# A change to a kernel

A Trainium2 kernel in Tile. Each change is traced through the code before it is run; then its result is given, and at the end why.

## The inputs

From the reference program:

~~~python
D_MODEL = 1024
BATCH = 1
SEQ = 2048
DEPTH = 1
HEAD_DIM = 64
FOX_HEADS = D_MODEL // (2 * HEAD_DIM)
FOX_WIDTH = FOX_HEADS * HEAD_DIM
MLA_HEADS = D_MODEL // (2 * HEAD_DIM)
MLA_NOPE_DIM = 64
MLA_ROPE_DIM = 32
MLA_QK_DIM = MLA_NOPE_DIM + MLA_ROPE_DIM
MLA_V_DIM = 64
MLA_WIDTH = MLA_HEADS * MLA_V_DIM
MIX_WIDTH = FOX_WIDTH + MLA_WIDTH
Q_LORA_RANK = 3 * D_MODEL // 8
KV_LORA_RANK = D_MODEL // 4
D_FF = 4 * D_MODEL
BLOCK_Q = 128
ROPE_THETA = 10000.0
EPS = 1e-6
OFF_FQ = 0
OFF_FK = OFF_FQ + FOX_WIDTH
OFF_FV = OFF_FK + FOX_WIDTH
OFF_FF = OFF_FV + FOX_WIDTH
OFF_CQ = OFF_FF + FOX_HEADS
OFF_CKV = OFF_CQ + Q_LORA_RANK
OFF_KR = OFF_CKV + KV_LORA_RANK
IN_COLS = OFF_KR + MLA_ROPE_DIM
kernel_name = "hymba_fox_mla_hybrid_block"
_drawn_inputs = setup_inputs
def setup_inputs(seed: int = 0) -> dict:
    key = jax.random.key(seed)
    ks = jax.random.split(key, 16)
    f32 = jnp.float32
    def w(k, shape, fan_in):
        return jax.random.normal(k, shape, f32) * (fan_in ** -0.5)
    def gain(k, shape):
        return 1.0 + 0.02 * jax.random.normal(k, shape, f32)
    x = jax.random.normal(ks[0], (BATCH, SEQ, D_MODEL), f32)
    offsets = jax.random.randint(ks[1], (BATCH, 1), 0, 64, dtype=jnp.int32)
    positions = jnp.arange(SEQ, dtype=jnp.int32)[None, :] + offsets
    return {
        "x": x,
        "positions": positions,
        "attn_norm_g": gain(ks[2], (DEPTH, D_MODEL)),
        "w_in": w(ks[3], (DEPTH, D_MODEL, IN_COLS), D_MODEL),
        "b_forget": 3.0 + 0.5 * jax.random.normal(ks[4], (DEPTH, FOX_HEADS), f32),
        "q_norm_g": gain(ks[5], (DEPTH, Q_LORA_RANK)),
        "w_uq": w(ks[6], (DEPTH, Q_LORA_RANK, MLA_HEADS * MLA_QK_DIM), Q_LORA_RANK),
        "kv_norm_g": gain(ks[7], (DEPTH, KV_LORA_RANK)),
        "w_ukv": w(ks[8], (DEPTH, KV_LORA_RANK, MLA_HEADS * (MLA_NOPE_DIM + MLA_V_DIM)), KV_LORA_RANK),
        "fox_out_g": gain(ks[9], (DEPTH, FOX_WIDTH)),
        "mla_out_g": gain(ks[10], (DEPTH, MLA_WIDTH)),
        "w_o": w(ks[11], (DEPTH, MIX_WIDTH, D_MODEL), MIX_WIDTH),
        "mlp_norm_g": gain(ks[12], (DEPTH, D_MODEL)),
        "w_up": w(ks[13], (DEPTH, D_MODEL, D_FF), D_MODEL),
        "w_down": w(ks[14], (DEPTH, D_FF, D_MODEL), D_FF),
        "final_norm_g": gain(ks[15], (D_MODEL,)),
    }
def setup_inputs(seed=0):
    import zlib
    import numpy as np
    out = dict(_drawn_inputs(seed))
    spreads = {}
    factors = {'q_norm_g': 4.874,
     'kv_norm_g': 3.222,
     'fox_out_g': 5.255,
     'mla_out_g': 5.031,
     'mlp_norm_g': 3.81,
     'final_norm_g': 2.856}
    for name, (base, spread) in spreads.items():
        noise = np.random.default_rng([zlib.crc32(name.encode()), seed]).standard_normal(out[name].shape)
        drawn = base * np.exp(spread * noise) if base else spread * noise
        out[name] = __import__('jax').numpy.asarray(drawn.astype(out[name].dtype))
    for name, factor in factors.items():
        out[name] = (out[name] * factor).astype(out[name].dtype)
    return out
~~~

## The kernel

This version passes the check below. Parts that the changes do not touch are left out, as marked.

~~~python
import math
from contextlib import ExitStack
import concourse.bass as bass
import concourse.tile as tile
from concourse import mybir
from concourse._compat import with_exitstack
F32 = mybir.dt.float32
F32R = mybir.dt.float32r
BF16 = mybir.dt.bfloat16
I32 = mybir.dt.int32
AF = mybir.ActivationFunctionType
ALU = mybir.AluOpType
AX = mybir.AxisListType
PSUM = bass.MemoryType.PSUM
DRAM = bass.MemoryType.DRAM
P = 128
D = 1024
S = 2048
NT = S // P
KD = D // P
HD = 64
H = 8
ROPE = 32
QKD = 96
RQ = 384
RKV = 256
# ... lines 27 to 29 left out
NC = FF // FC
OFF_FQ, OFF_FK, OFF_FV, OFF_FF, OFF_CQ, OFF_CKV, OFF_KR = 0, 512, 1024, 1536, 1544, 1928, 2184
# ... lines 32 to 35 left out
def f32v(ap):
    return ap.bitcast(F32)
@with_exitstack
def block_kernel(ctx, tc, x, positions, attn_norm_g, w_in, b_forget, q_norm_g, w_uq, kv_norm_g, w_ukv,
# ... lines 40 to 45 left out
    cst = ctx.enter_context(tc.tile_pool(name="cst", bufs=1))
    sml = ctx.enter_context(tc.tile_pool(name="sml", bufs=4))
    drm = ctx.enter_context(tc.tile_pool(name="drm", bufs=1, space=DRAM))
    def scratch(name, shape):
        return drm.tile(shape, F32, name=name)
    ident = cst.tile([P, P], F32, name="ident")
# ... lines 52 to 54 left out
    maskb = cst.tile([P, P], BF16, name="maskb")
    mhalf = cst.tile([P, 16], F32, name="mhalf")
    nc.vector.memset(mhalf, -0.5)
    onecol = cst.tile([P, 1], F32, name="onecol")
    nc.vector.memset(onecol, 1.0)
    def bcast(pool, src, n, name):
        t = pool.tile([P, n], F32, name=name)
        nc.sync.dma_start(t, src.broadcast_to([P, n]))
        return t
    def rstd(ssq, n, w=1):
        v = sml.tile([P, 4], F32, name="rs_v")[:, 0:w]
        nc.vector.tensor_scalar(v, ssq, 1.0 / n, EPS, ALU.mult, ALU.add)
        y = sml.tile([P, 4], F32, name="rs_y")[:, 0:w]
        nc.gpsimd.tensor_tensor(y, v, mhalf[:, 0:w], ALU.pow)
        t = sml.tile([P, 4], F32, name="rs_t")[:, 0:w]
        nc.vector.tensor_tensor(t, y, y, ALU.mult)
        nc.vector.tensor_tensor(t, t, v, ALU.mult)
        nc.vector.tensor_scalar(t, t, -0.5, 1.5, ALU.mult, ALU.add)
        r = sml.tile([P, 4], F32, name="rs_r")[:, 0:w]
        nc.vector.tensor_tensor(r, y, t, ALU.mult)
        return r
    def split_ps(hi, lo, ps, scale=None):
        if scale is None:
            nc.scalar.activation(hi, ps, AF.Copy)
            nc.vector.tensor_tensor(lo, ps, f32v(hi), ALU.subtract)
        else:
            nc.scalar.activation(hi, ps, AF.Copy, scale=scale)
            nc.vector.scalar_tensor_tensor(lo, ps, scale, f32v(hi), ALU.mult, ALU.subtract)
    def split_w(hi, lo, raw, eng="pool"):
        if eng == "pool":
            nc.gpsimd.tensor_scalar(hi, raw, 1.0, 1.0, ALU.mult, ALU.mult)
        else:
# ... lines 87 to 94 stand in the diff
        while True:
            due = [w for w in waiting if all_ or w[0] <= 0]
            if not due:
                return
            waiting.remove(due[0])
            due[0][1]()
    def mm3(ps, lhs, rhs, nk):
        for k in range(nk):
            lh, ll = lhs(k)
            rh, rl = rhs(k)
            nc.tensor.matmul(ps, lh, rh, start=(k == 0), stop=False)
            nc.tensor.matmul(ps, lh, rl, start=False, stop=False)
            nc.tensor.matmul(ps, ll, rh, start=False, stop=(k == nk - 1))
        for w in waiting:
# ... lines 109 to 116 stand in the diff
    fk = [scratch(f"fk{i}", [H, HD, S]) for i in range(2)]
    fv = scratch("fv", [S, H, 2 * HD])
    fb = scratch("fb", [2, P, P])
    krd = [scratch(f"krd{i}", [4, P, P]) for i in range(2)]
    mq = [scratch(f"mq{i}", [H, HD, S]) for i in range(2)]
    mr = [scratch(f"mr{i}", [2, P, S]) for i in range(2)]
    mk = [scratch(f"mk{i}", [H, HD, S]) for i in range(2)]
    mv = scratch("mv", [S, H, 2 * HD])
    mixT = scratch("mixT", [D, S])
    x2d = scratch("x2d", [S, D])
    xd = scratch("xd", [2, 10, P, 4, 4 * P])
    y0 = scratch("y0", [1024, D])
# ... lines 129 to 140 stand in the diff
            self.held[id(t)] = t, n
            return t
        def put(self, *tiles):
            for t in tiles:
                self.free.append(self.held.pop(id(t))[1])
        def ring(self, shape, dt=F32R):
# ... lines 147 to 153 stand in the diff
        s = slice(512 * parts[0], 512 * (parts[-1] + 1))
        tt = slice(4 * parts[0], 4 * (parts[-1] + 1))
        if kind == "fox":
            if a is not None:
                ld(f32v(a[0:HD, s]), fq[0][h, :, s])
                ld(f32v(a[HD:P, s]), fq[1][h, :, s])
                ld(f32v(b[0:HD, s]), fk[0][h, :, s])
                ld(f32v(b[HD:P, s]), fk[0][h, :, s])
                ld(f32v(c[0:HD, s]), fq[0][h, :, s])
                ld(f32v(d[0:HD, s]), fk[1][h, :, s])
        else:
            g, j = divmod(h, 4)
            for q, k, i2 in ((a, b, 0), (c, d, 1)):
                ld(f32v(q[0:HD, s]), mq[i2][h, :, s])
                ld(f32v(q[HD:QKD, s]), mr[i2][g, j * ROPE:(j + 1) * ROPE, s])
                ld(f32v(k[0:HD, s]), mk[i2][h, :, s])
                ld(f32v(k[HD:QKD, s]).rearrange("r (t k) -> r t k", k=P),
                   krd[i2].rearrange("g (t r) k -> r (g t) k", r=ROPE)[:, tt])
        if v is not None:
            load_v(kind, h, v, tt)
    def load_v(kind, h, v, tt):
        nc.sync.dma_start(f32v(v[:, tt]), (fv if kind == "fox" else mv).rearrange("(t p) h d -> h p t d", p=P)[h, :, tt])
    def load_decay(h, c, d):
        nc.gpsimd.memset(f32v(c[HD:HD + 2]), 1.0)
        nc.sync.dma_start(f32v(d[HD:HD + 2, :]).rearrange("i (t k) -> i t k", k=P),
                          fb.rearrange("i (t h) k -> h i t k", h=H)[h])
    def passes(kind, a, b, c, d):
# ... lines 181 to 217 stand in the diff
                src = ang
                for c in TWO_PI_PARTS:
                    nc.vector.scalar_tensor_tensor(r, n, -c, src, ALU.mult, ALU.add)
                    src = r
                if quarter:
                    nc.vector.tensor_scalar(r, r, math.pi / 2, None, ALU.add)
                nc.vector.tensor_scalar(r, r, 3.1415925, -3.1415925, ALU.min, ALU.max)
# ... lines 225 to 409 stand in the diff
                nc.vector.tensor_tensor(rt[:, :, 0:16], pq[:, :, 16:32], tb(sinm[:, t, 0:16]), ALU.mult)
                nc.vector.tensor_tensor(rt[:, :, 16:32], pq[:, :, 0:16], tb(sinm[:, t, 16:32]), ALU.mult)
                nc.gpsimd.tensor_tensor(ro, ro, rt, ALU.add)
                def turn(i=i, ro=ro):
                    for q in range(2):
                        nc.tensor.transpose(pr[:, q, tk(i)], ro[:, 4 * q:4 * q + 4].rearrange("p h r -> p (h r)"), ident)
# ... lines 416 to 468 stand in the diff
        place = [room[0][:, i] for i in range(4)] + [t[:, i] for t in room[1:] for i in range(2)]
        turns, due = [0], []
        pss = es.enter_context(tc.tile_pool(name="pss", bufs=2, space=PSUM))
        pspt = es.enter_context(tc.tile_pool(name="pspt", bufs=4, space=PSUM))
        def load_head(kind, h):
            if (kind, h) == ("fox", 0):
                tiles = first
                s8.put(*first)
            else:
                tiles = [big([P, S]) for _ in range(4)]
            v = big([P, NT, 2 * HD])
# ... lines 480 to 497 left out
        def score_steps(head, qb, st):
            ops, _ = head
# ... lines 500 to 505 left out
            def step(j, c):
                t = QB * qb + j
                k0, k1 = cuts(t)[c]
# ... lines 509 to 523 left out
                src = ps[:, 0:nb, 0:wb]
# ... lines 525 to 529 left out
            def norm(j):
# ... lines 531 to 542 left out
                for c, (k0, k1) in enumerate(cuts(QB * qb + j)):
                    pr = st["p"][j][c][1][:, 0:k1 - k0]
# ... lines 545 to 549 left out
        def value_steps(head, row0, qb, st):
# ... lines 551 to 554 left out
            def step(kt):
# ... lines 556 to 558 left out
                for j in range(j0, QB):
                    k0, prob = [p for p in st["p"][j] if p[0] <= kt * P][-1]
# ... lines 561 to 564 left out
                hi, lo = place[2 * n], place[2 * n + 1]
# ... lines 566 to 568 left out
            def product(kt):
# ... lines 570 to 572 left out
                if kt == 0:
                    st["o"] = pspt.tile([P, 512], F32, name="ps_t")
                hi, lo, o0 = parts.pop(kt)
# ... lines 576 to 587 left out
        def prepare_wo(half):
            raw = s8.get([P, 2, D], F32)
            for k2 in (2 * half, 2 * half + 1):
                nc.sync.dma_start(raw, w_o[2 * k2 * P:(2 * k2 + 2) * P, :].rearrange("(k p) d -> p k d", p=P))
                wh, wl = s8.get([P, 2, D]), s8.get([P, 2, D])
# ... lines 593 to 606 left out
        queue, heads, wo, at, at_v = [], {}, [], 0, 0
        def add(when, f):
            queue.append((when, len(queue), f))
        for n, (kind, h, qb) in enumerate(order):
# ... lines 611 to 625 left out
            b = max(at + SLACK, at_v)
            for kt in range(QB * qb + QB):
                add(b, lambda i=kt, u=unit: u["v"][i][0]())
                add(b + BEHIND, lambda i=kt, u=unit: u["v"][i][1]())
                b += min(QB, QB * qb + QB - kt)
            at_v = b
            if (kind, qb) == ("fox", 3) and h == H - 1:
                add(b + 9, lambda: prepare_wo(1))
            if (kind, qb) == ("mla", 1) and h == H - 1:
                add(at, lambda: prepare_wo(0))
        for _, _, f in sorted(queue, key=lambda q: q[:2]):
# ... lines 637 to 664 stand in the diff
        mt = s4.get([P, KD, P], F32)
        nc.sync.dma_start(mt, mixT.rearrange("(k p) s -> p k s", p=P)[:, :, tk(t)])
        sq = s4.get([P, KD, P], F32)
        nc.scalar.activation(sq, mt, AF.Square)
        nc.gpsimd.tensor_tensor(sq[:, 0::2], sq[:, 0::2], sq[:, 1::2], ALU.add)
        nc.gpsimd.tensor_tensor(sq[:, 0::4], sq[:, 0::4], sq[:, 2::4], ALU.add)
        mh, ml = s4.get([P, KD, P]), s4.get([P, KD, P])
        nc.scalar.activation(mh, mt, AF.Copy)
        nc.vector.tensor_tensor(ml, mt, f32v(mh), ALU.subtract)
        s4.put(mt)
        st = [mh, ml]
        def stats():
            pr = bank2()
# ... lines 678 to 687 left out
    def turn(b, j, ha, hb):
        ta, tb = bank2(), bank2()
        for h, tp in ((hb, tb), (ha, ta)):
# ... lines 691 to 741 left out
        raws = wraw[s]
# ... lines 743 to 758 left out
        st = cur.pop()
# ... lines 760 to 762 left out
        xt = s4.get([P, D], F32)
# ... lines 764 to 774 left out
        nc.scalar.activation(hn, xt, AF.Square, accum_out=ssq2[:, t:t + 1])
# ... lines 776 to 795 left out
    draw, dn, held = ([{} for _ in range(2 * NC)] for _ in range(3))
# ... lines 797 to 870 left out
    junk = pz.tile([P, 512], BF16, name="junk2")
# ... lines 872 to 875 left out
        i, half, right = ((1, 0, 0), (4, 1, 0), (6, 0, 1))[n]
# ... lines 877 to 898 left out
    uv = cc2 = None
# ... lines 900 to 906 left out
        hold5 = None
        for i, (qa, qb) in enumerate(ORDER):
# ... lines 909 to 933 left out
            def result(q, a, n):
                g = cc2[:, n]
                nc.vector.tensor_tensor(g, a, ps, ALU.add)
                nc.vector.scalar_tensor_tensor(g, g, 0.0, g, ALU.max, ALU.mult)
                pend.append(lambda b=b, c=c: out_store(b, c, q, g))
# ... lines 939 to 988 left out
    def tadd(a, b_, eng=None):
# ... lines 990 to 1009 left out
        def store():
            nc.sync.dma_start(out[rs, :], t[0])
            s4.put(t[0])
# ... lines 1013 to 1042 left out
        for i, (qa, qb) in enumerate(ORDER):
# ... lines 1044 to 1111 left out
def kernel(**inputs):
# ... lines 1113 to 1119 left out
    for name, a in host.items():
        arrays[f"in_{name}"] = a
        args.append(nc.dram_tensor(f"in_{name}", a.shape, mybir.dt.from_np(a.dtype), kind="ExternalInput").ap())
    args.append(nc.dram_tensor("out_0", (1, S, D), F32, kind="ExternalOutput").ap())
# ... lines 1124 to 1127 left out
~~~

## The check

Each version is built for the chip and then run in the instruction-level simulator with its race detector on. The run must end, and the outputs must be finite and agree with the reference within bounds. A version can fail by a data race, a semaphore race, a deadlock, NaN or inf, wrong values, a read of memory that it has not written, or a refusal by the build. The simulator fills memory that was never written with NaN and refuses most reads of bytes that still belong to an earlier tile. Tile gives a tile its slot at its first write; tiles of one tag take their slots in the order in which the code first writes them, while other ready work may be reordered; a deadlock over slots is found when the kernel is built.

## Change 1, to the kernel above

~~~diff
--- before.py
+++ after.py
@@ -87,8 +87,7 @@
             nc.scalar.activation(hi, raw, AF.Copy)
         nc.vector.tensor_tensor(lo, raw, f32v(hi), ALU.subtract)
     waiting = []
-    WB = 3
-    DEFER_X, DEFER_C = 2, 3
+    DEFER_C = 3
     def later(n, f):
         waiting.append([n, f])
     def flush(all_=True):
@@ -109,8 +108,6 @@
             w[0] -= 1
     def opd(w, sl=slice(None)):
         return lambda k: (w[0][:, k, sl], w[1][:, k, sl])
-    def opd4(w, sl=slice(None)):
-        return lambda k: (w[0][k // 4][:, k % 4, sl], w[1][k // 4][:, k % 4, sl])
     def tk(i):
         return slice(i * P, (i + 1) * P)
     fq = [scratch(f"fq{i}", [H, HD, S]) for i in range(2)]
@@ -129,12 +126,8 @@
     gd = scratch("gd", [2, NC, 4, P, 2, 512])
     class Slots:
         def __init__(self, name, n):
-            self.name, self.free, self.held, self.pools = name, [], {}, []
-            self.add(n)
-        def add(self, n):
-            n0 = len(self.pools)
-            self.pools += [ctx.enter_context(tc.tile_pool(name=f"{self.name}{n0 + i}", bufs=1)) for i in range(n)]
-            self.free += range(n0, n0 + n)
+            self.name, self.free, self.held = name, list(range(n)), {}
+            self.pools = [ctx.enter_context(tc.tile_pool(name=f"{name}{i}", bufs=1)) for i in range(n)]
         def get(self, shape, dt=F32R):
             n = self.free.pop(0)
             t = self.pools[n].tile(shape, dt, name=f"{self.name}_{n}")
@@ -147,7 +140,6 @@
             t = self.get(shape, dt)
             self.put(t)
             return t
-    s8 = Slots("big", 8)
     def load_parts(kind, h, tiles, parts):
         a, b, c, d, v = tiles
         ld = nc.sync.dma_start
@@ -181,37 +173,66 @@
         if kind == "fox":
             return [(a, b, P), (c, d, HD + 2)]
         return [(a, b, QKD), (a, d, QKD), (c, b, QKD)]
+    ORDER = [("A11", "B11"), ("A12", "B21"), ("S1", "T1"), ("S2", "T2"), ("A22", "T4"), ("S3", "T3"), ("S4", "B22")]
+    COMB = {"S1": ("A21", "A22", ALU.add, "A22"), "S3": ("A11", "A21", ALU.subtract, "A21"),
+            "S2": ("S1", "A11", ALU.subtract, "A11"), "S4": ("A12", "S2", ALU.subtract, "A12"),
+            "T1": ("B12", "B11", ALU.subtract, "B11"), "T3": ("B22", "B12", ALU.subtract, "B12"),
+            "T2": ("B22", "T1", ALU.subtract, "B22"), "T4": ("B21", "T2", ALU.subtract, "B21")}
+    def split(slots, shape, raw, eng=None):
+        hi, lo = slots.get(shape), slots.get(shape)
+        split_to(hi, lo, raw, eng)
+        return hi, lo
+    def split_to(hi, lo, raw, eng=None):
+        nc.scalar.activation(hi, raw, AF.Copy)
+        (eng or nc.vector).tensor_tensor(lo, raw, f32v(hi), ALU.subtract)
+    def combine(raws, q, eng=None, place=None):
+        a, b, op, old = COMB[q]
+        t = raws[old] if place is None else place
+        (eng or nc.gpsimd).tensor_tensor(t, raws[a], raws[b], op)
+        raws[q] = raws.pop(old) if place is None else place
+    s8, s4 = Slots("big", 16), Slots("mid", 18)
+    big = s8.ring
+    def mid(shape, dt=F32):
+        return s4.ring(shape, dt)
     with ExitStack() as es:
         pa = es.enter_context(tc.tile_pool(name="pa", bufs=1))
-        pw = es.enter_context(tc.tile_pool(name="pw", bufs=2))
-        pst = es.enter_context(tc.tile_pool(name="pst", bufs=2))
-        ptp = es.enter_context(tc.tile_pool(name="ptp", bufs=2, space=PSUM))
-        pmm = es.enter_context(tc.tile_pool(name="pmm", bufs=4, space=PSUM))
+        pps = es.enter_context(tc.tile_pool(name="pps", bufs=4, space=PSUM))
+        def bank2():
+            return pps.tile([P, 2, 512], F32, name="mm")
         def load_x(t):
-            xt = pst.tile([P, D], F32, name="xt")
-            nc.sync.dma_start(xt, x[t * P:(t + 1) * P, :])
+            xt = mid([P, D])
+            nc.sync.dma_start(xt, x[tk(t), :])
             return xt
+        def load_g_att():
+            g = s4.get([P, D], F32)
+            nc.sync.dma_start(g, attn_norm_g.broadcast_to([P, D]))
+            return g
         xts = [load_x(0)]
-        g_att = bcast(pa, attn_norm_g, D, "g_att")
-        cc = pa.tile([P, 3 * P + 16], F32, name="cc")
-        nc.sync.dma_start(cc, consts[:, P:])
-        cum_u = cc[:, 0:P]
-        cum_x = cc[:, P:2 * P]
-        inv_freq = cc[:, 3 * P:]
-        nc.vector.tensor_copy(maskb, cc[:, 2 * P:3 * P])
-        cos2 = pa.tile([P, NT, ROPE], F32, name="cos2")
-        sinm = pa.tile([P, NT, ROPE], F32, name="sinm")
+        g_att = load_g_att()
+        misc = s4.get([P, 1024], F32)
+        rope = s4.get([P, 2, NT, ROPE], F32)
+        cos2, sinm = rope[:, 0], rope[:, 1]
+        cum_u, cum_x, inv_freq = misc[:, 0:P], misc[:, P:2 * P], misc[:, 2 * P:2 * P + 16]
+        g_q, g_kv, b_f = misc[:, 272:272 + RQ], misc[:, 656:656 + RKV], misc[:, 912:912 + H]
         krf = pa.tile([P, NT, 40], F32, name="krf")
-        def rope_tables(pool):
-            pos_i = pool.tile([P, NT], I32, name="pos_i")
+        junk = pa.tile([P, D], BF16, name="junk")
+        def load_constants():
+            nc.sync.dma_start(misc[:, 0:2 * P], consts[:, P:3 * P])
+            nc.sync.dma_start(inv_freq, consts[:, 4 * P:])
+            for t, src in ((g_q, q_norm_g), (g_kv, kv_norm_g), (b_f, b_forget)):
+                nc.sync.dma_start(t, src.broadcast_to([P, t.shape[1]]))
+            m = mid([P, P])
+            nc.sync.dma_start(m, consts[:, 3 * P:4 * P])
+            nc.vector.tensor_copy(maskb, m)
+        def rope_tables():
+            pos_i = pa.tile([P, NT], I32, name="pos_i")
             nc.sync.dma_start(pos_i, positions.rearrange("b (t p) -> p (b t)", p=P))
-            pos = pool.tile([P, NT], F32, name="pos")
+            pos = pa.tile([P, NT], F32, name="pos")
             nc.vector.tensor_copy(pos, pos_i)
-            ang = pool.tile([P, NT, 16], F32, name="ang")
+            tmp = s4.get([P, 3, NT, 16], F32)
+            ang, n, r = tmp[:, 0], tmp[:, 1], tmp[:, 2]
             nc.vector.tensor_tensor(ang, pos.unsqueeze(2).broadcast_to([P, NT, 16]),
                                     inv_freq.unsqueeze(1).broadcast_to([P, NT, 16]), ALU.mult)
-            n = pool.tile([P, NT, 16], F32, name="rope_n")
-            r = pool.tile([P, NT, 16], F32, name="rope_r")
             for quarter in (0, 1):
                 nc.vector.tensor_scalar(n, ang, 1.0 / (2 * math.pi), 0.25 * quarter, ALU.mult, ALU.add)
                 nc.vector.tensor_scalar(n, n, RND, -RND, ALU.add, ALU.add)
@@ -225,185 +246,96 @@
                 dst = cos2 if quarter else sinm
                 nc.scalar.activation(dst[:, :, 16:32], r, AF.Sin)
                 nc.vector.tensor_scalar(dst[:, :, 0:16], dst[:, :, 16:32], 1.0 if quarter else -1.0, None, ALU.mult)
-        g_q = bcast(pa, q_norm_g, RQ, "g_q")
-        g_kv = bcast(pa, kv_norm_g, RKV, "g_kv")
-        b_f = bcast(pa, b_forget, H, "b_f")
-        junk = pa.tile([P, D], F32, name="junk")
-        def prep(g):
-            hi, lo = ([s8.get([P, 4, 512]) for _ in range(2)] for _ in range(2))
-            for i in range(4):
-                t = 4 * g + i
-                xt = xts.pop() if xts else load_x(t)
-                ssq = sml.tile([P, 1], F32, name="ssq")
-                nc.scalar.activation(junk, xt, AF.Square, accum_out=ssq)
-                r = rstd(ssq, D)
-                nc.vector.scalar_tensor_tensor(xt, xt, r, g_att, ALU.mult, ALU.mult)
-                def turn(i=i, xt=xt):
-                    tp = ptp.tile([P, KD, P], F32, name="tp")
-                    for k in range(KD):
-                        nc.tensor.transpose(tp[:, k], xt[:, tk(k)], ident)
-                    for n in range(2):
-                        split_ps(hi[n][:, :, tk(i)], lo[n][:, :, tk(i)], tp[:, 4 * n:4 * n + 4])
-                if g == 0:
-                    turn()
-                else:
-                    later(DEFER_X * (i + 1), turn)
-            return hi, lo
-        def load_w(n, nk, src):
-            parts = []
-            step = max(1, 1024 // n)
-            for p0 in range(0, nk, 4):
-                p1 = min(nk, p0 + 4)
-                hi = pw.tile([P, p1 - p0, n], F32R, name="w_hi", bufs=WB)
-                lo = pw.tile([P, p1 - p0, n], F32R, name="w_lo", bufs=WB)
-                parts.append((hi, lo))
-                for k0 in range(p0, p1, step):
-                    k1 = min(p1, k0 + step)
-                    raw = pw.tile([P, k1 - k0, n], F32, name="w_raw", bufs=3)
-                    for c0, ap in src(k0, k1):
-                        if len(ap.shape) == 4:
-                            for k in range(k1 - k0):
-                                d = raw[:, k, :].rearrange("p (h d) -> p h d", d=ap.shape[3])
-                                nc.sync.dma_start(d, ap[:, k])
-                        else:
-                            nc.sync.dma_start(raw[:, :, c0:c0 + ap.shape[2]], ap)
-                    split_w(hi[:, k0 - p0:k1 - p0], lo[:, k0 - p0:k1 - p0], raw)
-            return parts
-        def wop(w, sl=slice(None)):
-            return lambda k: (w[k // 4][0][:, k % 4, sl], w[k // 4][1][:, k % 4, sl])
+            s4.put(tmp)
+        def prep_operands(X, j):
+            for n in range(2):
+                X[f"B{n + 1}{j + 1}"] = [s8.get([P, 4, 512]) for _ in range(2)]
+        def prep(X, t):
+            j, i = t // 4 % 2, t % 4
+            xt = xts.pop() if xts else load_x(t)
+            ssq = sml.tile([P, 1], F32, name="ssq")
+            nc.scalar.activation(junk, xt, AF.Square, accum_out=ssq)
+            nc.vector.scalar_tensor_tensor(xt, xt, rstd(ssq, D), g_att, ALU.mult, ALU.mult)
+            tp = bank2()
+            for k in range(KD):
+                nc.tensor.transpose(tp[:, k // 4, tk(k % 4)], xt[:, tk(k)], ident)
+            for n in range(2):
+                hi, lo = X[f"B{n + 1}{j + 1}"]
+                split_ps(hi[:, :, tk(i)], lo[:, :, tk(i)], tp[:, n].rearrange("p (k s) -> p k s", k=4))
         win = w_in.rearrange("(k p) c -> p k c", p=P)
         uq = w_uq.rearrange("(k p) (h d) -> p k h d", p=P, d=QKD)
         ukv = w_ukv.rearrange("(k p) (h d) -> p k h d", p=P, d=2 * HD)
-        def load_in(*cols):
-            def src(k0, k1):
-                o, r = 0, []
-                for c0, cn in cols:
-                    r.append((o, win[:, k0:k1, c0:c0 + cn]))
-                    o += cn
-                return r
-            return load_w(sum(c[1] for c in cols), KD, src)
-        def to_cT(i, cn, nk, dst):
-            tp = ptp.tile([P, nk, P], F32, name="tp")
+        def load_latent(*cols):
+            n = sum(c[1] for c in cols)
+            parts = []
+            for half in range(2):
+                hi, lo = s8.get([P, 4, n]), s8.get([P, 4, n])
+                parts.append((hi, lo))
+                for k in (0, 2):
+                    raw, o = mid([P, 2, n]), 0
+                    for c0, cn in cols:
+                        nc.sync.dma_start(raw[:, :, o:o + cn], win[:, 4 * half + k:4 * half + k + 2, c0:c0 + cn])
+                        o += cn
+                    split_w(hi[:, k:k + 2], lo[:, k:k + 2], raw)
+            return parts
+        def load_heads(nk, src, d0, d1, h0, h1):
+            n = (h1 - h0) * (d1 - d0)
+            raw = mid([P, nk, n])
             for k in range(nk):
-                nc.tensor.transpose(tp[:, k], cn[:, k * P:(k + 1) * P], ident)
-            split_ps(dst[0][:, :, tk(i)], dst[1][:, :, tk(i)], tp)
-        def latents(g, hT):
-            cq = [pa.tile([P, 3, 512], F32R, name=f"cq{i}") for i in range(2)]
-            ck = [pa.tile([P, 2, 512], F32R, name=f"ck{i}") for i in range(2)]
-            for w, n, nn, gg, dst in ((load_in((OFF_CQ, RQ)), RQ, RQ, g_q, cq),
-                                      (load_in((OFF_CKV, 288), (OFF_FF, 8)), RKV, 296, g_kv, ck)):
-                for i in range(4):
-                    ps = pmm.tile([P, 512], F32, name="mm")
-                    mm3(ps[:, 0:nn], opd4(hT, tk(i)), wop(w), KD)
-                    ssq = sml.tile([P, 1], F32, name="ssq")
-                    nc.scalar.activation(junk[:, 0:n], ps[:, 0:n], AF.Square, accum_out=ssq)
-                    r = rstd(ssq, n)
-                    cn = pst.tile([P, n], F32, name="cn", bufs=4)
-                    nc.vector.scalar_tensor_tensor(cn, ps[:, 0:n], r, gg, ALU.mult, ALU.mult)
-                    if nn > n:
-                        nc.vector.tensor_copy(krf[:, 4 * g + i], ps[:, n:nn])
-                    later(DEFER_C, lambda i=i, cn=cn, n=n, dst=dst: to_cT(i, cn, n // P, dst))
+                nc.sync.dma_start(raw[:, k].rearrange("p (h d) -> p h d", d=d1 - d0), src[:, k, h0:h1, d0:d1])
+            hi, lo = s4.get([P, nk, n]), s4.get([P, nk, n])
+            split_w(hi, lo, raw)
+            return hi, lo
+        def latent(X, t, w, n, nn, gain, dst):
+            j, i = t // 4 % 2, t % 4
+            ps = bank2()[:, 0]
+            mm3(ps[:, 0:nn], lambda k: [a[:, k % 4, tk(i)] for a in X[f"B{k // 4 + 1}{j + 1}"]],
+                lambda k: [a[:, k % 4] for a in w[k // 4]], KD)
+            ssq = sml.tile([P, 1], F32, name="ssq")
+            nc.scalar.activation(junk[:, 0:n], ps[:, 0:n], AF.Square, accum_out=ssq)
+            cn = mid([P, n])
+            nc.vector.scalar_tensor_tensor(cn, ps[:, 0:n], rstd(ssq, n), gain, ALU.mult, ALU.mult)
+            if nn > n:
+                nc.vector.tensor_copy(krf[:, t], ps[:, n:nn])
+            def turn():
+                tp = bank2()[:, 0]
+                for k in range(n // P):
+                    nc.tensor.transpose(tp[:, tk(k)], cn[:, tk(k)], ident)
+                split_ps(dst[0][:, :, tk(i)], dst[1][:, :, tk(i)], tp[:, 0:n].rearrange("p (k s) -> p k s", s=P))
+            later(DEFER_C, turn)
+            flush(False)
+        def store_rows(ps, sc, dst, h0, tok):
+            hi, lo = mid([P, 2, 512], F32R), mid([P, 2, 512], F32R)
+            split_ps(hi, lo, ps, sc)
+            for s, dd in ((hi, dst[0]), (lo, dst[1])):
+                nc.scalar.dma_start(dd[h0:h0 + 4, :, tok].rearrange("(m h) d s -> (h d) m s", m=2), f32v(s))
+        def mla_rows(g, c, nk, w, dst, sc):
+            for half in range(2):
+                wh, wl = w[half]
+                ps = bank2()
+                for m in range(2):
+                    mm3(ps[:, m], lambda k: (wh[:, k, tk(m)], wl[:, k, tk(m)]), lambda k: (c[0][:, k], c[1][:, k]), nk)
                     flush(False)
-            return cq, ck
-        def store_rows(ps, sc, dst, h0, g):
-            sh = pst.tile([P, 512], F32R, name="st_hi", bufs=3)
-            sl = pst.tile([P, 512], F32R, name="st_lo", bufs=3)
-            split_ps(sh, sl, ps, sc)
-            for s, dd in ((sh, dst[0]), (sl, dst[1])):
-                nc.scalar.dma_start(dd[h0:h0 + 2, :, g * 512:(g + 1) * 512].rearrange("h d s -> (h d) s"), f32v(s))
-        def store_v(ps, n, dst, t, h0):
-            st = pst.tile([P, n, 2 * HD], F32R, name="st_v", bufs=3)
-            split_ps(st[:, :, 0:HD], st[:, :, HD:2 * HD], ps.rearrange("p (h d) -> p h d", d=HD))
-            nc.scalar.dma_start(dst[t * P:(t + 1) * P, h0:h0 + n, :], f32v(st))
-        def fox_qk(g, hT, c):
-            w = load_in((256 * c, 256))
-            dst, sc = (fq, 0.125) if c < 2 else (fk, None)
-            for m in range(2):
-                ps = pmm.tile([P, 512], F32, name="mm")
-                mm3(ps, wop(w, tk(m)), opd4(hT), KD)
-                store_rows(ps, sc, dst, (4 * c + 2 * m) % H, g)
-                flush(False)
-        def fox_v(g, hT, c):
-            w = load_in((OFF_FV + 256 * c, 256))
-            for i in range(4):
-                ps = pmm.tile([P, 512], F32, name="mm")
-                mm3(ps[:, 0:256], opd4(hT, tk(i)), wop(w), KD)
-                store_v(ps[:, 0:256], 4, fv, 4 * g + i, 4 * c)
-                flush(False)
-        def rotary_keys(g):
-            ts4 = slice(4 * g, 4 * g + 4)
-            kro = pst.tile([P, 4, ROPE], F32, name="kro", bufs=1)
-            krt = pst.tile([P, 4, ROPE], F32, name="krt", bufs=1)
-            nc.vector.tensor_tensor(kro, krf[:, ts4, 0:32], cos2[:, ts4], ALU.mult)
-            nc.vector.tensor_tensor(krt[:, :, 0:16], krf[:, ts4, 16:32], sinm[:, ts4, 0:16], ALU.mult)
-            nc.vector.tensor_tensor(krt[:, :, 16:32], krf[:, ts4, 0:16], sinm[:, ts4, 16:32], ALU.mult)
-            nc.vector.tensor_tensor(kro, kro, krt, ALU.add)
-            pk = ptp.tile([P, P], F32, name="tp")
-            nc.tensor.transpose(pk, kro.rearrange("p t r -> p (t r)"), ident)
-            kh = pst.tile([P, P], F32R, name="kh", bufs=1)
-            kl = pst.tile([P, P], F32R, name="kl", bufs=1)
-            split_ps(kh, kl, pk)
-            nc.scalar.dma_start(krd[0][g], f32v(kh))
-            nc.scalar.dma_start(krd[1][g], f32v(kl))
-        def forget_gates(pf):
-            def tl(name, dt=F32):
-                return pf.tile([P, P], dt, name=name)
-            z = tl("z")
-            nc.vector.tensor_tensor(z.rearrange("p (t h) -> p t h", h=H), krf[:, :, 32:40],
-                                    b_f.unsqueeze(1).broadcast_to([P, NT, H]), ALU.add)
-            e = tl("e")
-            nc.vector.tensor_scalar(e, z, -1.0, None, ALU.mult)
-            nc.vector.tensor_tensor(e, z, e, ALU.min)
-            nc.scalar.activation(e, e, AF.Exp)
-            u = tl("u")
-            nc.vector.tensor_scalar(u, e, 2.0, None, ALU.add)
-            nc.vector.reciprocal(u, u)
-            nc.vector.tensor_tensor(u, e, u, ALU.mult)
-            u2 = tl("u2")
-            nc.vector.tensor_tensor(u2, u, u, ALU.mult)
-            nc.vector.tensor_scalar(e, u2, 2.0 / 17, 2.0 / 15, ALU.mult, ALU.add)
-            for d in (13, 11, 9, 7, 5, 3, 1):
-                nc.vector.tensor_tensor(e, e, u2, ALU.mult)
-                nc.vector.tensor_scalar(e, e, 2.0 / d, None, ALU.add)
-            nc.vector.tensor_tensor(e, e, u, ALU.mult)
-            nc.vector.tensor_scalar(z, z, 0.0, None, ALU.min)
-            nc.vector.tensor_tensor(z, z, e, ALU.subtract)
-            pt = ptp.tile([P, 512], F32, name="tp")
-            nc.tensor.matmul(pt[:, 0:1], z, onecol, start=True, stop=True)
-            nc.vector.tensor_copy(u[:, 0:1], pt[:, 0:1])
-            nc.vector.tensor_copy(u2, u[:, 0:1].broadcast_to([P, P]))
-            pF = ptp.tile([P, 512], F32, name="tp")
-            nc.tensor.matmul(pF[:, 0:P], z, cum_u, start=True, stop=False)
-            nc.tensor.matmul(pF[:, 0:P], cum_x, u2, start=False, stop=True)
-            fh, fl = tl("fh", F32R), tl("fl", F32R)
-            split_ps(fh, fl, pF[:, 0:P], -1.0)
-            nc.scalar.dma_start(fb[0], f32v(fh))
-            nc.scalar.dma_start(fb[1], f32v(fl))
-        mscale = 1.0 / math.sqrt(QKD)
-        def mla_rows(g, c, nk, src, dst, sc):
-            w = load_w(512, nk, lambda k0, k1: [(0, src[:, k0:k1, :, 0:HD])])
-            for m in range(4):
-                ps = pmm.tile([P, 512], F32, name="mm")
-                mm3(ps, wop(w, tk(m)), opd(c), nk)
-                store_rows(ps, sc, dst, 2 * m, g)
-                flush(False)
-        def mla_v(g, ck):
-            w = load_w(512, 2, lambda k0, k1: [(0, ukv[:, k0:k1, :, HD:2 * HD])])
-            for i in range(4):
-                ps = pmm.tile([P, 512], F32, name="mm")
-                mm3(ps, opd(ck, tk(i)), wop(w), 2)
-                store_v(ps, H, mv, 4 * g + i, 0)
-                flush(False)
-        def mla_qrope(g, cq):
-            w = load_w(256, 3, lambda k0, k1: [(0, uq[:, k0:k1, :, HD:QKD])])
-            pr = ptp.tile([P, 2, 512], F32, name="tp")
+                store_rows(ps, sc, dst, 4 * half, slice(512 * g, 512 * g + 512))
+        def mla_v(g, ck, w):
+            for n in range(2):
+                ps = bank2()
+                for m in range(2):
+                    i = 2 * n + m
+                    mm3(ps[:, m], opd(ck, tk(i)), opd(w), 2)
+                    flush(False)
+                    st = mid([P, H, 2 * HD], F32R)
+                    split_ps(st[:, :, 0:HD], st[:, :, HD:], ps[:, m].rearrange("p (h d) -> p h d", d=HD))
+                    nc.scalar.dma_start(mv[tk(4 * g + i)], f32v(st))
+        def mla_qrope(g, cq, w):
+            pr = bank2()
             for i in range(4):
                 t = 4 * g + i
-                ps = pmm.tile([P, 512], F32, name="mm")
-                mm3(ps[:, 0:256], opd(cq, tk(i)), wop(w), 3)
-                pq = ps[:, 0:256].rearrange("p (h r) -> p h r", r=ROPE)
-                ro = pst.tile([P, H, ROPE], F32, name="ro", bufs=4)
-                rt = pst.tile([P, H, ROPE], F32, name="rt")
+                ps = bank2()[:, 0, 0:256]
+                mm3(ps, opd(cq, tk(i)), opd(w), 3)
+                pq = ps.rearrange("p (h r) -> p h r", r=ROPE)
+                tmp = mid([P, 2, H, ROPE])
+                ro, rt = tmp[:, 0], tmp[:, 1]
                 def tb(a):
                     return a.unsqueeze(1).broadcast_to([P, H, a.shape[-1]])
                 nc.vector.tensor_tensor(ro, pq, tb(cos2[:, t]), ALU.mult)
@@ -416,53 +348,229 @@
                 later(2, turn)
                 flush(False)
             def store():
-                for q in range(2):
-                    sh = pst.tile([P, 512], F32R, name="st_hi", bufs=3)
-                    sl = pst.tile([P, 512], F32R, name="st_lo", bufs=3)
-                    split_ps(sh, sl, pr[:, q], mscale)
-                    nc.scalar.dma_start(mr[0][q, :, g * 512:(g + 1) * 512], f32v(sh))
-                    nc.scalar.dma_start(mr[1][q, :, g * 512:(g + 1) * 512], f32v(sl))
+                hi, lo = mid([P, 2, 512], F32R), mid([P, 2, 512], F32R)
+                split_ps(hi, lo, pr, mscale)
+                for s, dd in ((hi, mr[0]), (lo, mr[1])):
+                    nc.scalar.dma_start(dd[:, :, 512 * g:512 * g + 512].rearrange("q p s -> p q s"), f32v(s))
             later(2, store)
-        hT = prep(0)
-        with tc.tile_pool(name="prope", bufs=1) as prope:
-            rope_tables(prope)
-        for g in range(4):
-            if g == 3:
+        def rotary_keys(g):
+            ts4 = slice(4 * g, 4 * g + 4)
+            tmp = s4.get([P, 4, 4, ROPE], F32)
+            kro, krt, kh, kl = (tmp[:, n] for n in range(4))
+            nc.vector.tensor_tensor(kro, krf[:, ts4, 0:32], cos2[:, ts4], ALU.mult)
+            nc.vector.tensor_tensor(krt[:, :, 0:16], krf[:, ts4, 16:32], sinm[:, ts4, 0:16], ALU.mult)
+            nc.vector.tensor_tensor(krt[:, :, 16:32], krf[:, ts4, 0:16], sinm[:, ts4, 16:32], ALU.mult)
+            nc.vector.tensor_tensor(kro, kro, krt, ALU.add)
+            pk = bank2()[:, 0, 0:P]
+            nc.tensor.transpose(pk, kro.rearrange("p t r -> p (t r)"), ident)
+            kh, kl = (a.rearrange("p t r -> p (t r)") for a in (kh, kl))
+            split_ps(kh.bitcast(F32R), kl.bitcast(F32R), pk)
+            nc.scalar.dma_start(krd[0][g], kh)
+            nc.scalar.dma_start(krd[1][g], kl)
+            s4.put(tmp)
+        def forget_gates():
+            tmp = s4.get([P, 6, P], F32)
+            z, e, u, u2, fh, fl = (tmp[:, n] for n in range(6))
+            nc.vector.tensor_tensor(z.rearrange("p (t h) -> p t h", h=H), krf[:, :, 32:40],
+                                    b_f.unsqueeze(1).broadcast_to([P, NT, H]), ALU.add)
+            nc.vector.tensor_scalar(e, z, -1.0, None, ALU.mult)
+            nc.vector.tensor_tensor(e, z, e, ALU.min)
+            nc.scalar.activation(e, e, AF.Exp)
+            nc.vector.tensor_scalar(u, e, 2.0, None, ALU.add)
+            nc.vector.reciprocal(u, u)
+            nc.vector.tensor_tensor(u, e, u, ALU.mult)
+            nc.vector.tensor_tensor(u2, u, u, ALU.mult)
+            nc.vector.tensor_scalar(e, u2, 2.0 / 17, 2.0 / 15, ALU.mult, ALU.add)
+            for d in (13, 11, 9, 7, 5, 3, 1):
+                nc.vector.tensor_tensor(e, e, u2, ALU.mult)
+                nc.vector.tensor_scalar(e, e, 2.0 / d, None, ALU.add)
+            nc.vector.tensor_tensor(e, e, u, ALU.mult)
+            nc.vector.tensor_scalar(z, z, 0.0, None, ALU.min)
+            nc.vector.tensor_tensor(z, z, e, ALU.subtract)
+            pf = bank2()
+            nc.tensor.matmul(pf[:, 0, 0:1], z, onecol, start=True, stop=True)
+            nc.vector.tensor_copy(u[:, 0:1], pf[:, 0, 0:1])
+            nc.vector.tensor_copy(u2, u[:, 0:1].broadcast_to([P, P]))
+            nc.tensor.matmul(pf[:, 1, 0:P], z, cum_u, start=True, stop=False)
+            nc.tensor.matmul(pf[:, 1, 0:P], cum_x, u2, start=False, stop=True)
+            split_ps(fh.bitcast(F32R), fl.bitcast(F32R), pf[:, 1, 0:P], -1.0)
+            nc.scalar.dma_start(fb[0], fh)
+            nc.scalar.dma_start(fb[1], fl)
+            s4.put(tmp)
+        mscale = 1.0 / math.sqrt(QKD)
+        def turn_operands(X):
+            raws = {}
+            for q in ("B11", "B12", "B21", "B22"):
+                raws[q] = s8.get([P, 4, 512], F32)
+                nc.gpsimd.tensor_tensor(raws[q], f32v(X[q][0]), f32v(X[q][1]), ALU.add)
+            for q in ("T1", "T3", "T2", "T4"):
+                combine(raws, q, nc.vector)
+            return raws
+        fraw, fop = {}, {}
+        def fox_load(c):
+            fraw[c] = {}
+            for q in ("A11", "A12", "A21", "A22"):
+                i, j = int(q[1]) - 1, int(q[2]) - 1
+                fraw[c][q] = t = s4.get([P, 4, 256], F32)
+                nc.sync.dma_start(t, win[:, 4 * j:4 * j + 4, 512 * c + 256 * i:512 * c + 256 * (i + 1)])
+        def fox_prep(n):
+            c, i = divmod(n, 7)
+            if c > 2:
+                return
+            raws = fraw[c]
+            q = ORDER[i][0]
+            fop[c, q] = split(s4, [P, 4, 256], raws[q])
+            if i == 1:
+                combine(raws, "S1", place=s4.get([P, 4, 256], F32))
+                combine(raws, "S3")
+                combine(raws, "S2")
+                combine(raws, "S4")
+            elif i:
+                s4.put(raws.pop(q))
+        def fox(g0, X, ahead):
+            uv, gs = s8.get([P, 2, 2, 512], F32), s8.get([P, 2, 2, 512], F32)
+            u, v = uv[:, 0], uv[:, 1]
+            add = nc.vector.tensor_tensor
+            hold5 = None
+            for n in range(21):
+                c, i = divmod(n, 7)
+                qa, qb = ORDER[i]
+                fox_prep(n + 2)
+                (wh, wl), (xh, xl) = fop.pop((c, qa)), X[qb]
+                ps = bank2()
+                if c < 2:
+                    for m in range(2):
+                        mm3(ps[:, m], lambda k: (wh[:, k, tk(m)], wl[:, k, tk(m)]), lambda k: (xh[:, k], xl[:, k]), 4)
+                else:
+                    pv = ps.rearrange("p a (b f) -> p (a b) f", f=256)
+                    for m in range(4):
+                        mm3(pv[:, m], lambda k: (xh[:, k, tk(m)], xl[:, k, tk(m)]), lambda k: (wh[:, k], wl[:, k]), 4)
+                s4.put(wh, wl)
+                def result(fi, tj, a, slot):
+                    g = gs[:, slot]
+                    add(g, a, ps, ALU.add)
+                    if c < 2:
+                        store_rows(g, 0.125 if c == 0 else None, (fq, fk)[c], 4 * fi,
+                                   slice(512 * (g0 + tj), 512 * (g0 + tj) + 512))
+                        return
+                    for m in range(2):
+                        st = mid([P, 2, 4, 2 * HD], F32R)
+                        split_ps(st[:, :, :, 0:HD], st[:, :, :, HD:],
+                                 g[:, m].rearrange("p (b h d) -> p b h d", b=2, d=HD))
+                        t0 = 512 * (g0 + tj) + 256 * m
+                        nc.scalar.dma_start(fv[t0:t0 + 256, 4 * fi:4 * fi + 4].rearrange("(b p) h d -> p b h d", p=P),
+                                            f32v(st))
+                if i == 0:
+                    nc.scalar.activation(u, ps, AF.Copy)
+                elif i == 1:
+                    result(0, 0, u, 1)
+                elif i == 2:
+                    hold5 = ps
+                elif i == 3:
+                    add(u, u, ps, ALU.add)
+                    add(v, u, hold5, ALU.add)
+                elif i == 4:
+                    add(u, u, ps, ALU.add)
+                elif i == 5:
+                    result(1, 1, v, 0)
+                    result(1, 0, u, 1)
+                else:
+                    result(0, 1, v, 0)
+                if c == 2:
+                    s8.put(*X.pop(qb))
+                elif i == 3:
+                    fox_load(c + 1)
+                ahead(c, i)
+            s8.put(uv, gs)
+        wcq = load_latent((OFF_CQ, RQ))
+        Xn = {}
+        first = None
+        def ahead(p, c, i):
+            nonlocal wcq, g_att, first
+            if c < 2:
+                return
+            if p == 0:
+                if i == 0:
+                    g_att = load_g_att()
+                elif i in (1, 3):
+                    prep_operands(Xn, i // 2)
+                if 2 <= i < 6:
+                    prep(Xn, 8 + 2 * (i - 2))
+                    prep(Xn, 9 + 2 * (i - 2))
+                if i == 5:
+                    wcq = load_latent((OFF_CQ, RQ))
+            elif i == 1:
                 first = [s8.get([P, S]) for _ in range(4)]
-            cq, ck = latents(g, hT)
-            fox_qk(g, hT, 0)
-            if g == 3:
-                load_parts("fox", 0, [*first, None], range(3))
-            fox_qk(g, hT, 1)
-            mla_rows(g, cq, 3, uq, mq, mscale)
-            nxt = prep(g + 1) if g < 3 else None
-            rotary_keys(g)
-            fox_qk(g, hT, 2)
-            if g == 3:
-                with tc.tile_pool(name="pfg", bufs=1) as pf:
-                    forget_gates(pf)
-            mla_qrope(g, cq)
-            fox_qk(g, hT, 3)
-            mla_rows(g, ck, 2, ukv, mk, None)
-            if g == 3:
-                load_parts("fox", 0, [*first, None], [3])
+                load_parts("fox", 0, [*first, None], range(2))
+                load_parts("fox", 0, [*first, None], range(2, 4))
                 load_decay(0, *first[2:])
-            fox_v(g, hT, 0)
-            mla_v(g, ck)
-            fox_v(g, hT, 1)
+        for p in range(2):
+            X, Xn = Xn, {}
+            g0 = 2 * p
+            wuq = wqr = None
+            cq = [[s8.get([P, 3, 512]) for _ in range(2)] for _ in range(2)]
+            for i in range(8):
+                if p == 0:
+                    if i % 4 == 0:
+                        prep_operands(X, i // 4)
+                    prep(X, i)
+                latent(X, 8 * p + i, wcq, RQ, RQ, g_q, cq[i // 4])
+                if i == 0 and p == 0:
+                    load_constants()
+                if i == 1:
+                    wuq = [load_heads(3, uq, 0, HD, 4 * n, 4 * n + 4) for n in range(2)]
+                    wqr = load_heads(3, uq, HD, QKD, 0, H)
+                if i == 3 and p == 0:
+                    rope_tables()
+            s4.put(g_att)
+            for w in wcq:
+                s8.put(*w)
+            wck = load_latent((OFF_CKV, 288), (OFF_FF, 8))
             flush()
-            for t in hT:
-                s8.put(*t)
-            hT = nxt
+            for n in range(2):
+                mla_rows(g0 + n, cq[n], 3, wuq[n:] if False else wuq, mq, mscale)
+            for n in range(2):
+                mla_qrope(g0 + n, cq[n], wqr)
+            ck = [[s4.get([P, 2, 512]) for _ in range(2)] for _ in range(2)]
+            latent(X, 8 * p, wck, RKV, 296, g_kv, ck[0])
+            latent(X, 8 * p + 1, wck, RKV, 296, g_kv, ck[0])
+            for w in (*wuq, wqr):
+                s4.put(*w)
+            for c in cq:
+                s8.put(*c)
+            raws = turn_operands(X)
+            wuk = load_heads(2, ukv, 0, HD, 0, H)
+            wuv = load_heads(2, ukv, HD, 2 * HD, 0, H)
+            fox_load(0)
+            for i in range(2, 8):
+                latent(X, 8 * p + i, wck, RKV, 296, g_kv, ck[i // 4])
+            for w in wck:
+                s8.put(*w)
+            s8.put(*X.pop("B12"))
+            for q in ("T1", "T2", "T4", "T3"):
+                X[q] = split(s8, [P, 4, 512], raws[q])
+                s8.put(raws[q])
+            wk = [(wuk[0][:, :, 256 * n:256 * n + 256], wuk[1][:, :, 256 * n:256 * n + 256]) for n in range(2)]
+            mla_rows(g0, ck[0], 2, wk, mk, None)
+            flush()
+            for n in range(2):
+                rotary_keys(g0 + n)
+            mla_rows(g0 + 1, ck[1], 2, wk, mk, None)
+            s4.put(*wuk)
+            fox_prep(0)
+            if p:
+                forget_gates()
+            mla_v(g0, ck[0], wuv)
+            fox_prep(1)
+            mla_v(g0 + 1, ck[1], wuv)
+            s4.put(*wuv, *ck[0], *ck[1])
+            fox(g0, X, lambda c, i: ahead(p, c, i))
+        flush()
+        s4.put(misc, rope)
     go = cst.tile([P, KD], F32, name="go")
     nc.sync.dma_start(go[:, 0:4], fox_out_g.rearrange("o (k p) -> p (o k)", p=P))
     nc.sync.dma_start(go[:, 4:8], mla_out_g.rearrange("o (k p) -> p (o k)", p=P))
     QB = 4
-    s8.add(8)
-    s4 = Slots("mid", 18)
-    big = s8.ring
-    def mid(shape, dt=F32):
-        return s4.ring(shape, dt)
     with ExitStack() as es:
         sma = es.enter_context(tc.tile_pool(name="sma", bufs=4))
         room = [s8.get([P, 4, 512]), s4.get([P, 2, 512]), s4.get([P, 2, 512])]
@@ -637,28 +745,12 @@
             f()
         for t, sl in zip(room, (s8, s4, s4)):
             sl.put(t)
-    ORDER = [("A11", "B11"), ("A12", "B21"), ("S1", "T1"), ("S2", "T2"), ("A22", "T4"), ("S3", "T3"), ("S4", "B22")]
     pz = ctx.enter_context(tc.tile_pool(name="pz", bufs=1))
-    COMB = {"S1": ("A21", "A22", ALU.add, "A22"), "S3": ("A11", "A21", ALU.subtract, "A21"),
-            "S2": ("S1", "A11", ALU.subtract, "A11"), "S4": ("A12", "S2", ALU.subtract, "A12"),
-            "T1": ("B12", "B11", ALU.subtract, "B11"), "T3": ("B22", "B12", ALU.subtract, "B12"),
-            "T2": ("B22", "T1", ALU.subtract, "B22"), "T4": ("B21", "T2", ALU.subtract, "B21")}
     ssq2 = pz.tile([P, NT], F32, name="ssq2")
     pcs = [ctx.enter_context(tc.tile_pool(name=f"pc{i}", bufs=1, space=PSUM)) for i in range(4)]
     def bank2():
         pcs.append(pcs.pop(0))
         return pcs[-1].tile([P, 2, 512], F32, name="mm")
-    def split(slots, shape, raw, eng=None):
-        hi, lo = slots.get(shape), slots.get(shape)
-        split_to(hi, lo, raw, eng)
-        return hi, lo
-    def split_to(hi, lo, raw, eng=None):
-        nc.scalar.activation(hi, raw, AF.Copy)
-        (eng or nc.vector).tensor_tensor(lo, raw, f32v(hi), ALU.subtract)
-    def combine(raws, q, eng=None):
-        a, b, op, place = COMB[q]
-        (eng or nc.gpsimd).tensor_tensor(raws[place], raws[a], raws[b], op)
-        raws[q] = raws.pop(place)
     g_m = pz.tile([P, D], F32, name="g_m")
     nc.sync.dma_start(g_m, mlp_norm_g.broadcast_to([P, D]))
     def fetch(t, first):
~~~

### Trace

1. The hunks, in order.
   - Constants: `WB` and `DEFER_X` go; `DEFER_C = 3` stays.
   - `opd4` goes.
   - `Slots` loses `add`; all its pools are made in the constructor.
   - The early `s8 = Slots("big", 8)` goes.
   - The projection phase is rewritten. `s8` (16) and `s4` (18) are made before it, `ORDER`/`COMB`/`split`/`combine` move up, and PSUM becomes one pool `pps`, tag `mm`, 4 bufs of 2 banks. The x tiles, `cn`, the raw weights of `load_latent` and `load_heads` and the row and v stores become `s4` ring tiles. Fox q/k/v use a 7-product scheme over `X["Bnj"]`.
   - The MLA, rotary, gate and fox helpers are rewritten, with a driver over two passes p of eight token tiles.
   - `s8.add(8)` and the later `s4`, `big`, `mid` go, as do the later copies of `ORDER`, `COMB` and `split`.

2. Space. `s8` tiles are at most [P,4,512] fp32 = 8192 B, so 16 × 8192 = 131072 B. `s4` tiles are at most 4096 B (`misc` is 1024 × 4, `rope` is 2·16·32·4), so 18 × 4096 = 73728 B. Together that is 204800 B. `pa` holds `krf` 2560, `junk` 2048, `pos_i` 64 and `pos` 64, which is 4736 B. After this phase `pz` holds at least `g_m` 4096, `junk2` 1024 and `ssq2` 64, which is 5184 B, beside the same 204800 B in the version before. The phase's total is therefore below one that already fits.

3. PSUM. `pps` has 4 bufs of [P,2,512] fp32 = 4096 B, two banks each, so 8 banks. The Trainium skill's PSUM page gives 8 banks of 2 KiB per partition. The pool closes with `es`, before the attention pools write. It fits exactly.

4. Constants. The old code loaded `consts[:, P:]` and took `cum_u`, `cum_x`, the mask and `inv_freq` at 0, P, 2P and 3P of it. The new code loads `consts[:, P:3P]` into `misc[:, 0:2P]`, the mask from `3P:4P` and `inv_freq` from `4P:`. In `misc` the ranges 0–256, 256–272, 272–656, 656–912 and 912–920 are disjoint. The values land where they are read.

5. What does a ring tile promise? `get` does `n = self.free.pop(0)`, and `ring` does `self.put(t)` at once, which appends `n` at the tail. A `mid` tile is thus safe only until the free list has gone round. Each pool has `bufs=1`, so a later tile on slot n waits for the release of the earlier one, which depends on all accessors of the earlier tile, those emitted later included. The deferred users need a count, among them `cn` in `latent`, read by `turn` under `later(DEFER_C, turn)`.

6. `s4` gets at the start, from free [0..17].
   - `xts = [load_x(0)]`: slot 0, put back at the tail.
   - `g_att` 1, `misc` 2, `rope` 3 are held. Free: [4..17, 0].
   - `wcq = load_latent(...)`: two halves times `for k in (0, 2)`, so four `mid` raws: 4, 5, 6, 7. Free: [8..17, 0, 4, 5, 6, 7].

7. Pass p = 0, trip i = 0. `prep(X, 0)` takes `xts.pop()`, with no get. `latent` does `cn = mid([P, n])`: slot 8 (cn0). `load_constants` does `m = mid([P, P])`: slot 9. Free: [10..17, 0, 4, 5, 6, 7, 8, 9].

8. Trip i = 1. xt1 takes 10 and cn1 takes 11. Then come three `load_heads`, each one ring raw and two held gets:
   - wuq[0]: raw 12, held 13 and 14.
   - wuq[1]: raw 15, held 16 and 17.
   - wqr: raw 0, held 4 and 5.

   Slot 0's old xt0 has had its transposes emitted in `prep(X, 0)`, so that reuse is sound. Free: [6, 7, 8, 9, 10, 11, 12, 15, 0], nine slots.

9. Trip i = 2: xt2 takes 6, cn2 takes 7. The raws of `load_latent` in those slots were read by `split_w` already, so this is sound. Free: [8, 9, 10, 11, 12, 15, 0, 6, 7].

10. Trip i = 3: `prep(X, 3)` calls `load_x(3)`, which takes slot 8. Has cn0's `turn` been emitted by then? `mm3` ends with `for w in waiting:` / `w[0] -= 1`, once per call, and each `latent` makes one call. cn0's entry is queued with 3 after latent 0's own `mm3`. Latent 1 brings it to 2, latent 2 to 1, latent 3 to 0. `flush(False)` runs it at the end of latent 3, which is after `prep(X, 3)` has written xt3. `prep` makes no `mm3` call. The transposes `nc.tensor.transpose(tp[:, tk(k)], cn[:, tk(k)], ident)` of cn0 come after the DMA into xt3 on the same one-buffer slot.

11. Can reordering rescue it? xt3's DMA needs cn0 released, and so needs turn 0's transposes. Those write a fresh `tp = bank2()[:, 0]`, tag `mm`. In code order the `mm` first writes are: `tp` of prep 3 (transposes of xt3), `ps` of latent 3, then `tp` of turn 0. Tiles of one tag are first written in that order, so turn 0's `tp` cannot get its slot before prep 3's `tp`. That tile needs xt3, which needs cn0's release. The cycle is xt3 → cn0 release → turn 0's `tp` → prep 3's `tp` → xt3. No schedule breaks it. Four `mm` buffers do not help, because the order of first writes is the block, not the number of buffers.

12. Could the count be off by one? All 18 slots are accounted for: held 1, 2, 3, 13, 14, 16, 17, 4, 5 (nine), ring nine. Between cn0 and xt3 fall these gets: m, xt1, cn1, nine in `load_heads`, xt2, cn2, which is 14. The free list after cn0 had 14 others [9..17, 0, 4, 5, 6, 7], so get 15, xt3, is slot 8 itself. `rope_tables` comes only after latent 3 and changes nothing here.

13. Remaining places, briefly. In `mla_qrope`, `pr` is first written by turn 0, after ps2, and is read by `store` two `mm3` calls after trip 3; the list order keeps the turns before the store. In `fox`, `hold5` is held only from i = 2 to i = 3. `combine` with `place` keeps A22 for i = 4. `wuq[n:] if False else wuq` is just `wuq`. GpSimd operands in `split_w`, `combine` and `turn_operands` are SBUF, so the PSUM ban on that engine is kept.

14. Weighing. Space, PSUM and constants close. The ring reuse of slot 8 while cn0 still awaits its transposes is certain on every schedule and falls in the first pass, at the fourth token tile. The forecast is a deadlock over slots, found when the kernel is built.

Verdict before the run: it deadlocks (chance of passing: 5 in 100).

### Result

The version deadlocked.

~~~text
DeadlockException: Deadlock detected!
Tile mid_13_1261 (needed by I-1262, InstDMACopy from kernel.py::415) is waiting for a slot of tag 'mid_13' (without tag= or offset=, a tile's tag is its name) of pool 'mid13' (bufs=1); all of that tag's slots are held by mid_13_380.
Tile mid_14_1263 (needed by I-1264, InstDMACopy from kernel.py::415) is waiting for a slot of tag 'mid_14' (without tag= or offset=, a tile's tag is its name) of pool 'mid14' (bufs=1); all of that tag's slots are held by mid_14_381.
Tile mid_16_1265 (needed by I-1266, InstDMACopy from kernel.py::415) is waiting for a slot of tag 'mid_16' (without tag= or offset=, a tile's tag is its name) of pool 'mid16' (bufs=1); all of that tag's slots are held by mid_16_388.
Tile mid_17_1267 (needed by I-1268, InstDMACopy from kernel.py::415) is waiting for a slot of tag 'mid_17' (without tag= or offset=, a tile's tag is its name) of pool 'mid17' (bufs=1); all of that tag's slots are held by mid_17_389.
Tile mid_15_878 (needed by I-879, InstDMACopy from kernel.py::277) is waiting for a slot of tag 'mid_15' (without tag= or offset=, a tile's tag is its name) of pool 'mid15' (bufs=1); all of that tag's slots are held by mid_15_640.
Tile mid_8_467 (needed by I-468, InstDMACopy from kernel.py::204) is waiting for a slot of tag 'mid_8' (without tag= or offset=, a tile's tag is its name) of pool 'mid8' (bufs=1); all of that tag's slots are held by mid_8_289.
Tile mid_11_567 (needed by I-568, InstDMACopy from kernel.py::204) is waiting for a slot of tag 'mid_11' (without tag= or offset=, a tile's tag is its name) of pool 'mid11' (bufs=1); all of that tag's slots are held by mid_11_364.
Tile big_0_859 (needed by I-864, InstTensorScalarPtr from kernel.py::85) is waiting for a slot of tag 'big_0' (without tag= or offset=, a tile's tag is its name) of pool 'big0' (bufs=1); all of that tag's slots are held by big_0_208.
[cut]
~~~

## Trying a fix

Steps 10 and 11 found it: mid_8_467 is xt3 on cn0's slot, mid_8_289; mid_11_567 is xt4 on cn1's, mid_11_364. Each cn must stay held until its `turn`. Beside it, `load_constants` follows the first `latent`, which reads `g_q` unwritten; it moves ahead. The message is cut.

~~~diff
--- before.py
+++ after.py
@@ -294,5 +294,5 @@
             ssq = sml.tile([P, 1], F32, name="ssq")
             nc.scalar.activation(junk[:, 0:n], ps[:, 0:n], AF.Square, accum_out=ssq)
-            cn = mid([P, n])
+            cn = s4.get([P, n], F32)
             nc.vector.scalar_tensor_tensor(cn, ps[:, 0:n], rstd(ssq, n), gain, ALU.mult, ALU.mult)
             if nn > n:
@@ -303,4 +303,5 @@
                     nc.tensor.transpose(tp[:, tk(k)], cn[:, tk(k)], ident)
                 split_ps(dst[0][:, :, tk(i)], dst[1][:, :, tk(i)], tp[:, 0:n].rearrange("p (k s) -> p k s", s=P))
+                s4.put(cn)
             later(DEFER_C, turn)
             flush(False)
@@ -515,7 +516,7 @@
                         prep_operands(X, i // 4)
                     prep(X, i)
-                latent(X, 8 * p + i, wcq, RQ, RQ, g_q, cq[i // 4])
                 if i == 0 and p == 0:
                     load_constants()
+                latent(X, 8 * p + i, wcq, RQ, RQ, g_q, cq[i // 4])
                 if i == 1:
                     wuq = [load_heads(3, uq, 0, HD, 4 * n, 4 * n + 4) for n in range(2)]
~~~

A slot returns to `s4` only once its transposes are emitted, so program order is a valid schedule. Up to four cn are held. The tightest place follows `fox_load(0)`: two held, two cn outstanding, four `ck`, four split weights and four raws leave two slots, enough for the next two cn before a turn returns one. No byte is added. `g_q` is written before its first read. A fault elsewhere in the rewritten phase remains the risk. Chance of passing: 83 in 100.

The patched version passed the check.

The run confirms the three hunks together, though not on a chip; no run tested the `load_constants()` move alone. Holding `cn` cures the slot fault, and the move writes `g_q` before its first read. Nothing of the change is undone, but up to four slots leave the ring while turns wait. A smaller `DEFER_C` would shorten the delay; no run tried it, and every ring get before a turn would have to be counted again. In `mla_qrope`, `tmp` also has a deferred reader, but its count holds.

## Why change 1 failed

Tile's rule decides the case: a slot is free after its last accessor, and tiles of one tag are first written in code order. That the `mm` tag closes the cycle is likely, since the printed part of the message names no `mm` tile. Before the change `cn` had its own tag with `bufs=4` against a delay of three.

The second fault has its own rule: a read takes what was written before it in code, and bytes never written are NaN in the simulator. Before the change `g_q` was loaded by `bcast` ahead of the first `latents`.

On a chip. The build stops while the instructions are being ordered, so no program exists and nothing reaches a chip.

The trace in hindsight. The forecast was right. Steps 10 to 12 decided it and hold against the message. The held tiles of step 8 (13, 14, 16, 17) also appear as holders.

Step 4 is false in "The values land where they are read": the failing version calls `latent(X, 8 * p + i, wcq, RQ, RQ, g_q, cq[i // 4])` for token tile 0 before `load_constants()`, so `g_q` is read before the DMA that writes it. The trace missed this second fault. It was never run, because the build stopped first; the patched version calls `load_constants()` before `latent`.

Step 11 rests on the code-order rule for the `mm` tag, which the printed message does not show.

To carry over. When a tile with a deferred reader moves to a ring that frees its slot at allocation, count the ring's gets until the reader is emitted, and check whether the reader can run only after the tile that lands on that slot is written, be it through data or, as here, through the order of first writes in a shared tag. When a load moves into a helper, check that the helper's call stands before the first read.
